# A change to a kernel

A Trainium2 kernel in Tile. Each change is traced through the code before it is run; then its result is given, and at the end why.

## The inputs

From the reference program:

~~~python
D_MODEL = 1024
BATCH = 1
SEQ = 128
DEPTH = 1
DEC_BATCH = 1
DEC_SEQ = 512
PAST_LEN = 128
GRID_W = 64
D_HYENA = 1024
N_HEADS = 16
HEAD_DIM = 64
D_ATTN = N_HEADS * HEAD_DIM
WIN_ROWS_MAX = 8
WIN_COLS = 16
FILTER_EMB = 33
FILTER_BANDS = (FILTER_EMB - 1) // 2
FILTER_HIDDEN = 64
DECAY_TARGET = 1e-2
FAST_DECAY_PCT = 0.3
SLOW_DECAY_PCT = 1.5
MIN_DECAY = math.log(DECAY_TARGET) / SLOW_DECAY_PCT
MAX_DECAY = math.log(DECAY_TARGET) / FAST_DECAY_PCT
DECAY_SHIFT = 0.05
LN_EPS = 1e-5
ALPHA = (2.0 * DEPTH) ** 0.25
BETA = (8.0 * DEPTH) ** -0.25
D_IN = 4 * D_HYENA + 4 * D_ATTN + 2 * D_MODEL
NEG_INF = -1e30
kernel_name = "hyena_natten_gated_deepnorm_step"
_drawn_inputs = setup_inputs
def setup_inputs(seed: int = 0) -> dict:
    key = jax.random.key(seed)
    ks = jax.random.split(key, 24)
    def nrm(k, shape, s):
        return jax.random.normal(k, shape, jnp.float32) * s
    return {
        "x_prompt": nrm(ks[0], (BATCH, SEQ, D_MODEL), 1.0),
        "x_sample": nrm(ks[1], (DEC_BATCH, DEC_SEQ, D_MODEL), 1.0),
        "c": nrm(ks[2], (DEC_BATCH, D_MODEL), 1.0),
        "cache_k": nrm(ks[3], (DEC_BATCH, DEPTH, PAST_LEN, N_HEADS, HEAD_DIM), 1.0),
        "cache_v": nrm(ks[4], (DEC_BATCH, DEPTH, PAST_LEN, N_HEADS, HEAD_DIM), 1.0),
        "c_ctx": nrm(ks[5], (D_MODEL,), 1.0),
        "w_ada": nrm(ks[6], (DEPTH, D_MODEL, 3 * D_MODEL), 0.5 * D_MODEL ** -0.5),
        "b_ada": nrm(ks[7], (DEPTH, 3 * D_MODEL), 0.02),
        "w_in": nrm(ks[8], (DEPTH, D_MODEL, D_IN), D_MODEL ** -0.5),
        "conv_w": nrm(ks[9], (DEPTH, 3, 3 * D_HYENA), 0.5),
        "conv_b": nrm(ks[10], (DEPTH, 3 * D_HYENA), 0.02),
        "filt_w1": nrm(ks[11], (DEPTH, FILTER_EMB, FILTER_HIDDEN), FILTER_EMB ** -0.5),
        "filt_b1": nrm(ks[12], (DEPTH, FILTER_HIDDEN), 0.1),
        "filt_w2": nrm(ks[13], (DEPTH, FILTER_HIDDEN, FILTER_HIDDEN), FILTER_HIDDEN ** -0.5),
        "filt_b2": nrm(ks[14], (DEPTH, FILTER_HIDDEN), 0.1),
        "filt_w3": nrm(ks[15], (DEPTH, FILTER_HIDDEN, 2 * D_HYENA), 0.1 * FILTER_HIDDEN ** -0.5),
        "filt_freq": 1.0 + nrm(ks[16], (DEPTH, 2, FILTER_HIDDEN), 0.1),
        "hyena_d": nrm(ks[17], (DEPTH, D_HYENA), 0.5),
        "rpb": nrm(ks[18], (DEPTH, N_HEADS, 2 * WIN_ROWS_MAX - 1, 2 * WIN_COLS - 1), 0.1),
        "w_bh": nrm(ks[19], (DEPTH, D_HYENA, D_MODEL), BETA * D_HYENA ** -0.5),
        "w_ba": nrm(ks[20], (DEPTH, D_ATTN, D_MODEL), BETA * D_ATTN ** -0.5),
        "w_out": nrm(ks[21], (DEPTH, D_MODEL, D_MODEL), BETA * D_MODEL ** -0.5),
        "ln_g": 1.0 + nrm(ks[22], (DEPTH, D_MODEL), 0.01),
        "ln_b": nrm(ks[23], (DEPTH, D_MODEL), 0.01),
    }
def setup_inputs(seed=0):
    import zlib
    import numpy as np
    out = dict(_drawn_inputs(seed))
    spreads = {}
    factors = {'c': 2.863,
     'cache_k': 8.0,
     'cache_v': 8.0,
     'conv_w': 3.017,
     'conv_b': 8.0,
     'filt_w1': 4.364,
     'filt_b1': 8.0,
     'filt_w2': 4.569,
     'filt_b2': 8.0,
     'filt_w3': 4.2,
     'filt_freq': 8.0,
     'hyena_d': 4.01,
     'rpb': 8.0,
     'w_bh': 3.058,
     'w_ba': 4.928,
     'w_out': 2.879,
     'ln_g': 5.65,
     'ln_b': 5.817}
    for name, (base, spread) in spreads.items():
        noise = np.random.default_rng([zlib.crc32(name.encode()), seed]).standard_normal(out[name].shape)
        drawn = base * np.exp(spread * noise) if base else spread * noise
        out[name] = __import__('jax').numpy.asarray(drawn.astype(out[name].dtype))
    for name, factor in factors.items():
        out[name] = (out[name] * factor).astype(out[name].dtype)
    return out
~~~

## The kernel

This version passes the check below. Parts that the changes do not touch are left out, as marked.

~~~python
import math
from contextlib import ExitStack
import numpy as np
import concourse.bass as bass
import concourse.tile as tile
from concourse import mybir
from concourse._compat import with_exitstack
F32 = mybir.dt.float32
F32R = mybir.dt.float32r
AF = mybir.ActivationFunctionType
ALU = mybir.AluOpType
PSUM = bass.MemoryType.PSUM
D = 1024
LP = 128
LS = 512
NK = 8
NT = 640
HALF = 320
PC = 0
SC = 128
# ... lines 21 to 26 left out
BIG = 1e30
T_Q, T_K, T_V, T_GA, T_MH, T_MA, T_BH, T_BA, T_WO = 32, 40, 48, 56, 64, 72, 80, 88, 96
# ... lines 29 to 35 left out
TWIN = ((0, 320), (320, 704), (320, 704), (704, 1024))
@with_exitstack
def tile_hyena_natten_step(ctx: ExitStack, tc: tile.TileContext, a, o):
    nc = tc.nc
    P = 128
    def f(ap):
        return ap.bitcast(F32)
# ... lines 43 to 48 left out
    def load_to(dst, src):
        ins = nc.sync.dma_start(dst, src)
        last[:] = [ins]
        if pinned[0]:
            tc.keep_in_program_order(ins)
    def weave(main, side, n_main, n_side):
        done, taken = 0, 0
        for _ in main:
            done += 1
            while taken * n_main < done * n_side:
                if next(side, StopIteration) is StopIteration:
                    break
                taken += 1
        for _ in side:
            pass
    def now(gen):
        while True:
            try:
                next(gen)
            except StopIteration as end:
                return end.value
    left, right = ctx.enter_context(ExitStack()), ctx.enter_context(ExitStack())
    const = left.enter_context(tc.tile_pool(name="const", bufs=1))
    wp = left.enter_context(tc.tile_pool(name="wp", bufs=2))
    yhp = left.enter_context(tc.tile_pool(name="yhp", bufs=1))
    hp = right.enter_context(tc.tile_pool(name="hp", bufs=1, side="right"))
    ps_mm = ctx.enter_context(tc.tile_pool(name="ps_mm", bufs=4, space=PSUM))
    ps_ax = ctx.enter_context(tc.tile_pool(name="ps_ax", bufs=4, space=PSUM))
    def aux(name):
        return ps_ax.tile([P, 512], F32, tag="aux", name=name)
    def acc(name):
        return ps_mm.tile([P, 512], F32, tag="mm", name=name)
    def split(dst_h, dst_l, src, eng=None):
        hi = nc.scalar.activation(dst_h, src, AF.Copy)
        return hi, (eng or nc.vector).tensor_tensor(dst_l, src, f(dst_h), op=ALU.subtract)
    def row(pool, tag, name, dt=F32, bufs=NK + 1, n=NT):
        return pool.tile([P, NT + 4 if tag == "yh" else NT], dt, tag=tag, bufs=bufs, name=name)[:, :n]
    out = {"x0": {}}
    dram = ctx.enter_context(tc.tile_pool(name="dram", bufs=1, space=bass.MemoryType.DRAM))
    yh_d, ya_d, mh_d, ma_d, yu_d = (dram.tile([NK, P, NT], F32, tag=t, name=t) for t in ("yh_d", "ya_d", "mh_d", "ma_d", "yu_d"))
    v_d = dram.tile([4, P, 1280], F32, tag="v_d", name="v_d")
    tok_d = dram.tile([16, P, NT], F32, tag="tok_d", name="tok_d")
    def load_pack(i):
        pack = const.tile([P, sum(n for _, n in PACKS[i])], F32, tag=f"pack{i}", name=f"pack{i}")
        load_to(pack[:], a[f"pack{i}"])
        c0 = 0
        for name, n in PACKS[i]:
            out[name] = pack[:, c0 : c0 + n]
            c0 += n
    load_pack(0)
    cc, sel = out["cc"], out["sel"]
    bss = const.tile([P, 2, NK], F32, tag="bss", name="bss")
    hH = hp.tile([P, NK, NT], F32R, tag="hH", name="hH")
    hL = hp.tile([P, NK, NT], F32R, tag="hL", name="hL")
    st = const.tile([P, NK, 32], F32, tag="st", name="st")
    early, raws, banks = {}, {}, {}
    def wraw(i):
        raws[i] = wp.tile([P, 1024], F32, tag="raw", name=f"raw{i}")
        load_to(raws[i][:], a["wall"][i])
    def wtile(i, eng=None, dst=None, width=P):
        if i in early:
            return early.pop(i)
        if i not in raws:
            wraw(i)
        if dst is None:
            wh = wp.tile([P, 1024], F32R, tag="wh", name=f"wh{i}")
            wl = wp.tile([P, 1024], F32R, tag="wl", bufs=3, name=f"wl{i}")
            dst = [wh[:]], [wl[:]]
        raw, n = raws.pop(i), 1024 // len(dst[0])
        if eng == "dma":
            (wh,), (wl,) = dst
            nc.scalar.activation(wl, raw[:], AF.Copy, scale=-1.0)
            nc.gpsimd.dma_start(wl, a["wall"][i], accum_op=ALU.add)
            nc.scalar.activation(wh, raw[:], AF.Copy)
        else:
            for j, (wh, wl) in enumerate(zip(*dst)):
                split(wh, wl, raw[:, n * j : n * j + n], eng)
        return [[w[c // n][:, c % n : c % n + width] for c in range(0, 1024, width)] for w in dst]
    def mm3(out, lh, ll, rh, rl, start=True, stop=True):
        nc.tensor.matmul(out, lh, rh, start=start, stop=False, skip_group_check=True)
        nc.tensor.matmul(out, lh, rl, start=False, stop=False, skip_group_check=True)
        nc.tensor.matmul(out, ll, rh, start=False, stop=stop, skip_group_check=True)
    def bank(i, ps_pair=None):
        return ps_pair or [acc(f"mm{i}_{hf}") for hf in range(2)]
    def accumulate(ps, w, k, xh, xl, lead=(0, 1, 2)):
        passes = (w[0], xh), (w[0], xl), (w[1], xh)
        for i in lead:
            wt, x = passes[i]
            for hf in range(2):
                nc.tensor.matmul(
                    ps[hf][:, :HALF], wt[k], x[:, hf * HALF : (hf + 1) * HALF],
                    start=(i == 0 and k == 0), stop=(i == lead[2] and k == NK - 1), skip_group_check=True,
                )
    def proj(i, xh=None, xl=None, eng=None, dst=None):
        if i in banks:
            return banks.pop(i)
        w = wtile(i, eng, dst)
        ps = bank(i)
        for k in range(NK):
            accumulate(ps, w, k, xh[k] if xh else hH[:, k], xl[k] if xl else hL[:, k])
            if k < NK - 1:
                yield
        return ps
# ... lines 152 to 154 left out
    hw = hy.enter_context(tc.tile_pool(name="hw", bufs=1, side="right"))
    hwa_stack = ctx.enter_context(ExitStack())
    hwa = hwa_stack.enter_context(tc.tile_pool(name="hwa", bufs=1))
    def temp(tag, name, bufs=1):
# ... lines 159 to 163 left out
    def sin_layer(n, fs, w, src, dst):
        ar = temp("e", f"arg{n}")[:n]
        kr = temp("plus", f"turns{n}")[:n]
        ps = [aux(f"ps_f{n}{hf}") for hf in range(2)]
# ... lines 168 to 216 left out
        def begin(i, dst=None, ps_pair=None):
# ... lines 218 to 223 left out
        spare = const.tile([P, 1], F32, tag="spare", name="spare")
# ... lines 225 to 277 left out
                w9 = hw.tile([P, 2, 1024], F32R, tag="X", name="w9")
# ... lines 279 to 291 left out
        raw = out["dft"]
# ... lines 293 to 296 left out
        for nd, src in ((ndH, dftH), (ndL, dftL)):
# ... lines 298 to 350 left out
        s2 = src(2)
# ... lines 352 to 379 left out
        pp = aux(f"fp{q}")
# ... lines 381 to 401 left out
        lo, hi = yield from proj(i, eng="dma")
# ... lines 403 to 414 left out
    CS = (slice(0, HALF), slice(HALF, NT))
    def gate(th, p, one=1.0):
        nc.vector.scalar_tensor_tensor(th, th, one, p[:, :HALF], op0=ALU.add, op1=ALU.mult)
    def gate_tile(i, dst, eng=None):
        ps = yield from proj(i, eng=eng)
        for p, cs in zip(ps, CS):
            nc.scalar.activation(dst[:, cs], p[:, :HALF], AF.Tanh, scale=0.5)
            gate(dst[:, cs], p)
# ... lines 423 to 460 left out
        X = hw.tile([P, 10, 256], F32, tag="X", name=f"X{q}")
# ... lines 462 to 481 left out
        pp = aux(f"p_X{q}")
# ... lines 483 to 555 left out
    def values(m, home=None):
        w = [wtile(T_V + 2 * m + i, "dma", width=256) for i in range(2)]
        ps = [acc(f"v{m}_{i}") for i in range(2)]
        def passes(k):
            wh, wl = w[k // 4][0][k % 4], w[k // 4][1][k % 4]
            return ((hH, wh, k == 0, False), (hL, wh, False, False), (hH, wl, False, k == NK - 1))
        for half in range(2):
            ks = range(4 * half, 4 * half + 4)
            for k in ks:
                for x, wk, first, last in passes(k):
                    for t in range(4):
                        nc.tensor.matmul(
                            ps[t // 2][:, t % 2 * 256 : t % 2 * 256 + 256], x[:, k, P * t : P * t + P], wk,
                            start=first and t % 2 == 0, stop=last, skip_group_check=True,
                        )
                yield
            if half:
                parts = [ps[0][:], ps[1][:]]
            else:
                pe = acc(f"ve{m}")
            for k in ks:
                for x, wk, first, last in passes(k):
                    nc.tensor.matmul(pe[:, :256], x[:, k, P * 4 :], wk, start=first, stop=last, skip_group_check=True)
            yield
        if home is None:
            v = out[f"v{m}"] = slot(m, "v", f"v{m}")
            for c, p in ((0, parts[0]), (512, parts[1]), (1024, pe[:, :256])):
                nc.scalar.activation(v[:, c : c + p.shape[-1]], p, AF.Copy)
        else:
            for i, p in enumerate(parts):
                v = hwa.tile([P, NG + 1], F32, tag="cv", bufs=2, name=f"v{m}_{i}")
                nc.scalar.activation(v[:, :512], p, AF.Copy)
                nc.scalar.activation(v[:, 512:640], pe[:, 128 * i : 128 * i + 128], AF.Copy)
                nc.sync.dma_start(home[m][:, 512 * i : 512 * i + 512], v[:, :512])
                nc.sync.dma_start(home[m][:, 1024 + 128 * i : 1152 + 128 * i], v[:, 512:640])
                if i == 0:
                    nc.sync.dma_start(o["new_v"][:, m * 256 : m * 256 + 256], v[:, :256])
            yield
            return
        nc.sync.dma_start(o["new_v"][:, m * 256 : m * 256 + 256], v[:, :256])
        yield
# ... lines 597 to 601 left out
    SUMS = ("t2", "t3", "t1", "t4")
    def token_sums(r):
# ... lines 604 to 609 left out
        def keep(name, t):
            at_ = 4 * SUMS.index(name) + 2 * r
            hi, lo = (row(yhp, "yh", f"{name}{r}{i}", F32R) for i in range(2))
# ... lines 613 to 615 left out
        nc.vector.tensor_tensor(a_, part(hH, 0, 1), part(hL, 0, 1), op=ALU.add)
        yield
        nc.vector.tensor_tensor(b_, part(hH, 0, 0), a_, op=ALU.subtract)
        nc.vector.tensor_tensor(b_, b_, part(hL, 0, 0), op=ALU.add)
# ... lines 620 to 622 left out
        nc.vector.tensor_tensor(a_, part(hH, 1, 1), a_, op=ALU.subtract)
        nc.vector.tensor_tensor(a_, a_, part(hL, 1, 1), op=ALU.add)
# ... lines 625 to 631 left out
        step(b_, 1, 0, ALU.subtract)
# ... lines 633 to 635 left out
    def braid(x, y):
        gens = [x, y]
        while gens:
            for g in list(gens):
                if next(g, StopIteration) is StopIteration:
# ... lines 641 to 643 left out
    def chain(*gens):
        for g in gens:
            yield from g
    with tc.manual_schedule(engines={mybir.EngineType.PE, mybir.EngineType.DVE, mybir.EngineType.Activation}):
        prologue()
    tc.keep_in_program_order(last[0])
    head = quarter_head(0)
    next(head)
    dft_consts()
    weave(head, filter_spectrum(0), 2 + NK, N_FILTER)
    pinned[0] = False
    sums = chain(token_sums(0), token_sums(1))
    def along(main, side, every):
        for i, _ in enumerate(main):
            if i % every == 0:
                next(side, None)
            yield
    for q in range(3):
        weave(along(chain(quarter_head(q + 1), quarter_tail(q), values((2, 3, 1)[q], v_d)), sums, 6),
              chain(long_conv(q), braid(long_conv_back(q), filter_spectrum(q + 1))), 6 * NK + N_VALUES, N_CONV + N_BACK + N_FILTER)
    ident = out["ident"]
    def rows(h):
        return slice(64 * h, 64 * h + 64)
    def blk(b, n):
        return slice(LP + 64 * b, LP + 64 * (b + n))
    PS_ = slice(PC, PC + LP)
    SLOT = dict(q=NT, ql=NT, k=896, kl=896, v=5 * 256)
    def slot(j, tag, name, dt=F32):
        pool = out["slots_l" if j % 2 == 0 else "slots_q" if tag[0] == "q" else "slots_r"]
        return pool.tile([P, SLOT[tag]], dt, tag=tag, name=name)
    def whole(t):
# ... lines 675 to 681 stand in the diff
        parts = (
            ((slice(256, 576), slice(0, HALF)),) if hf else
            ((slice(0, 128), slice(0, 128)), (slice(128, 256), slice(192, 320)), (slice(576, NT), B7))
# ... lines 685 to 700 stand in the diff
        parts = (
            ((slice(128, 192), whole, src[:, :64]), (slice(320, 832), heads_of, two(src[:, 64:HALF]))) if hf else
            ((slice(704, 768), whole, src[:, B7]), (slice(0, 128), whole, src[:, B01]), (KP, whole, src[:, PS_]))
        )
        for cs, shape, x in parts:
            nc.scalar.activation(shape(k[:, cs]), x, AF.Copy, scale=sign)
        if not hf:
# ... lines 708 to 723 stand in the diff
        yield from quarter_tail(3)
# ... lines 725 to 734 stand in the diff
    def attention_setup():
        nonlocal at, sp, tp
        hy.close()
        sp = ac.enter_context(tc.tile_pool(name="sp", bufs=1, side="right"))
        tp = left.enter_context(tc.tile_pool(name="tp", bufs=1))
# ... lines 740 to 759 stand in the diff
        load_to(tm[:], a["bias"][hd])
        return tm
    def score(dst, j, qs, ks):
        q, ql, k, kl = (out[f"{t}{j}"] for t in ("q", "ql", "k", "kl"))
        for i, (x, y) in enumerate(((q, k), (ql, k), (q, kl))):
            for h in range(2):
                nc.tensor.matmul(dst[h], x[rows(h), qs], y[rows(h), ks], start=i == 0, stop=i == 2, skip_group_check=True)
    def scores(j, b, s):
# ... lines 768 to 808 stand in the diff
        nc.tensor.matmul(dst, lhs, rhs, start=start, stop=stop, skip_group_check=True)
    head = {}
    def block_scores(n, s):
        j, b = divmod(n, 4)
        if b == 0:
            cv = at.tile([P, P], F32, tag="cacheV", bufs=2, name=f"cv{j}")
            load_to(cv[:], a["cv"][:, j * P : j * P + P])
# ... lines 816 to 852 stand in the diff
            for h in range(2):
                lhs = head[j]["cv"][:, rows(h)] if t is None else val(j, t, h)
                pvm(o_[rows(h)], lhs, head[j]["t", b][h][:, i * P : i * P + P], i == 0, i == 2)
        gated(j, o_, *((slice(192 + P * b, 320 + P * b),) if b < 3 else (slice(576, NT), B7)))
    def prompt_values(j, o_):
        for h in range(2):
            pvm(o_[rows(h)], val(j, 0, h), head[j]["t", 2][h][:, 384:], True, True)
        gated(j, o_, PS_)
    def tiled(i):
        ns = [n for n in (2 * i, 2 * i + 1) if n < 4 * NK]
        ss = {n: [aux(f"s{n}_{h}") for h in range(2)] for n in ns} or {0: [aux(f"ov{i}_{h}") for h in range(2)]}
        spare = [t[:, 384:] for n, pair in ss.items() if n % 4 or not ns for t in pair]
        for n in ns:
            block_scores(n, ss[n])
        for n in (2 * i - 4, 2 * i - 3):
            if n >= 0:
                block_values(n, spare.pop(0))
        j, b = divmod(2 * i - 4, 4)
        if b == 2 and j >= 0:
            if not spare:
# ... lines 873 to 885 stand in the diff
            yield
            if 0 < i < 17:
                turned(i)
# ... lines 889 to 896 stand in the diff
            return lambda i, k: tok[name][i][k // 2][:, HALF * (k % 2) : HALF * (k % 2) + HALF]
        i0, j = int(name[1]) - 1, int(name[2]) - 1
        return lambda i, k: (hH, hL)[i][:, 4 * i0 + k, CS[j]]
# ... lines 900 to 995 stand in the diff
            return slot(0, ("q", "ql", "k", "kl")[i], f"yhs{i}", F32R)[:, :NT]
        return row(yhp, "yh", f"yhs{i}", F32R)[:] if i < 13 else row(tp, "tr", f"yhs{i}", F32R, 4)[:]
    yhH, yhL, yraw = [], [], {}
    def yh_raw(n):
        if n not in (4, 5):
            if n % 2 == 0:
                out["stage"] = slot(0, "v", f"yhraw{n}")
            yraw[n] = out["stage"][:, NT * (n % 2) : NT * (n % 2) + NT]
        else:
            yraw[n] = slot(1, ("q", "ql")[n % 2], f"yhraw{n}")[:]
        load_to(yraw[n], yh_d[n])
    def yh_split(n):
# ... lines 1008 to 1047 stand in the diff
        yh_split(n)
        if n in (3, 4):
            yh_raw(n + 3)
    mp = tail.enter_context(tc.tile_pool(name="mp", bufs=1, side="right"))
    lp = left.enter_context(tc.tile_pool(name="lp", bufs=1))
    yaHs, yaLs = (hp.tile([P, NK, NT], F32R, tag=t, name=f"ya_{t}") for t in ("hH", "hL"))
    yaH, yaL = ([t[:, n] for n in range(NK)] for t in (yaHs, yaLs))
    gbc = lp.tile([P, 2, D], F32, tag="gbc", name="gbc")
    def gate_rows():
        for k in range(NK):
            raw = slot(k % 2, "v", f"gate{k}")[:, :D]
            load_to(raw, a["wgate"][k])
            yield
            for c in range(2):
                s_ = st[:, k, c : c + 1]
                if k == 0:
                    ins = nc.vector.tensor_scalar_mul(gbc[:, c], raw, s_)
                else:
                    ins = nc.vector.scalar_tensor_tensor(gbc[:, c], raw, s_, gbc[:, c], op0=ALU.mult, op1=ALU.add)
                if c == 0:
                    tc.keep_in_program_order(ins)
    wo = {}
    def wo_row(t, i, n):
        return lp.tile([P, D], F32R, tag=f"{t}{i}", name=f"{t}{i}_{n}")[:]
    def out_weight(k):
        raw = wp.tile([P, D], F32, tag="raw", name=f"wo{k}")
        load_to(raw[:], a["wall"][T_WO + k])
        if k < 4:
            wh, wl = (wo_row(t, k, T_WO + k) for t in ("woh", "wol"))
        else:
            if k < 6:
                wh = slot(k - 4, "v", f"woh{k}", F32R)[:, :D]
            else:
                wh = wp.tile([P, D], F32R, tag="wh", name=f"woh{k}")[:]
            if k == 5:
                wl = wp.tile([P, D], F32R, tag="raw", name="wol5")[:]
            else:
                wl = wp.tile([P, D], F32R, tag="wl", bufs=3, name=f"wol{k}")[:]
        wo[k] = wh, wl
        split(wh, wl, raw[:])
    def mixed(src, n, tag, bufs):
        th = row(mp, tag, f"{tag}{n}", bufs=bufs)
        load_to(th[:], src[n])
        return th
    side = gate_rows()
    mhs = []
    for n in range(NK):
        ps = now(proj(T_BH + n, yhH, yhL, dst=[[wo_row(t, 0, T_BH + n)] for t in ("woh", "wol")] if n == 2 else None))
        wraw(T_BH + n + 2)
        th = mixed(mh_d, n, "mh", NK)
        mhs.append(th)
        for p, cs in zip(ps, CS):
            gate(th[:, cs], p)
        raw = slot(1, ("q", "ql")[n % 2], f"yaraw{n}")
# ... lines 1102 to 1107 left out
    def gate_bias():
        quarter = lp.tile([P, 1], F32R, tag="quarter", name="quarter")
        nc.scalar.activation(quarter[:], eps[:], AF.Copy, scale=0.0, bias=0.25)
        b0 = wp.tile([P, D], F32, tag="raw", name="b0")
        load_to(b0[:], a["rows"][0:1].to_broadcast([P, D]))
        for c in range(2):
            for c0, n in ((0, 384), (384, 384), (768, 256)):
                cs = slice(c0, c0 + n)
                gt = out["slots_r"].tile([P, 2, 384], F32R, tag="kl" if (c0 // 384 + c) % 2 else "k", name="gt")
# ... lines 1117 to 1122 left out
    for n in range(NK):
        ps = now(proj(T_BA + n, yaH, yaL))
        if n < NK - 2:
            wraw(T_BA + n + 2)
        th = mixed(ma_d, n, "ma", 3)
        for p, cs in zip(ps, CS):
# ... lines 1129 to 1142 left out
        c0 = PC if t == 0 else SC + (t - 1) * P
# ... lines 1144 to 1148 left out
        for part in parts:
# ... lines 1150 to 1166 left out
        for i, (src, c, n) in enumerate(ps):
# ... lines 1168 to 1175 left out
        ins = nc.vector.reciprocal(mv[:, 2:3], mv[:, 2:3])
# ... lines 1177 to 1195 left out
        ps = out_tile(t, ((0, 512), (512, 256), (768, 256)) if t == 4 else ())
# ... lines 1197 to 1224 left out
        for i, fn in enumerate((np.cos, np.sin)):
# ... lines 1226 to 1238 left out
    return np.roll(t.reshape(8, 8, 8, 1024).transpose(1, 0, 2, 3), 1, axis=0).reshape(512, 1024)
# ... lines 1240 to 1249 left out
    wall = np.concatenate(
        [ktiles(w_in[:, : 48 * 128]), w_v, ktiles(w_in[:, 56 * 128 :]), ktiles(g["w_bh"][0]), ktiles(g["w_ba"][0]), g["w_out"][0].reshape(8, 128, 1024)], axis=0)
# ... lines 1252 to 1262 left out
    bias = np.full((16, 128, 1024), -BIG, np.float32)
# ... lines 1264 to 1267 left out
    spans = (
        (0, 24, 64, np.maximum(qc - 8, 0)), (320, 16, 0, qc), (576, 16, 128, qc - 16), (832, 24, 0, 8 + np.minimum(qc - 8, 0)),
    )
    for c, w, b0, lo in spans:
# ... lines 1272 to 1281 left out
        wall=wall, convw=convw, hyd=g["hyena_d"][0].reshape(8, 128).T,
        fw1=g["filt_w1"][0], fw2=np.concatenate([w2, w2], axis=1), fw3=np.concatenate([w3, w3], axis=0),
        fs1=np.stack([b1, fr[0]], axis=1), fs2=np.concatenate([fs2, fs2], axis=0),
        bias=bias, ck=ck, cv=g["cache_v"][0, 0].reshape(128, 1024),
# ... lines 1286 to 1288 left out
    for i, parts in enumerate(PACKS):
        pack, c0 = np.zeros((128, sum(n for _, n in parts)), np.float32), 0
# ... lines 1291 to 1313 left out
~~~

## The check

Each version is built for the chip and then run in the instruction-level simulator with its race detector on. The run must end, and the outputs must be finite and agree with the reference within bounds. A version can fail by a data race, a semaphore race, a deadlock, NaN or inf, wrong values, a read of memory that it has not written, or a refusal by the build. The simulator fills memory that was never written with NaN and refuses most reads of bytes that still belong to an earlier tile. Tile gives a tile its slot at its first write; tiles of one tag take their slots in the order in which the code first writes them, while other ready work may be reordered; a deadlock over slots is found when the kernel is built.

## Change 1, to the kernel above

~~~diff
--- before.py
+++ after.py
@@ -675,7 +675,9 @@
         return t
     def heads_of(t):
         return two(t)[:, :, :P]
-    def q_half(j, hf, src):
+    def at_once(fn):
+        fn()
+    def q_half(j, hf, src, then=at_once):
         if f"q{j}" not in out:
             out[f"q{j}"], out[f"ql{j}"] = [slot(j, t, f"{t}{j}", F32R) for t in ("q", "ql")]
         q, ql = out[f"q{j}"], out[f"ql{j}"]
@@ -685,16 +687,18 @@
         )
         for cs, ss in parts:
             nc.scalar.activation(q[:, cs], src[:, ss], AF.Copy, scale=0.125)
-        for cs, ss in parts:
-            nc.vector.scalar_tensor_tensor(ql[:, cs], src[:, ss], 0.125, f(q[:, cs]), op0=ALU.mult, op1=ALU.subtract)
+        def lows():
+            for cs, ss in parts:
+                nc.vector.scalar_tensor_tensor(ql[:, cs], src[:, ss], 0.125, f(q[:, cs]), op0=ALU.mult, op1=ALU.subtract)
+        then(lows)
     def queries(j):
-        for hf, p in enumerate((yield from proj(T_Q + j))):
+        for hf, p in enumerate((yield from proj(T_Q + j, eng="dma"))):
             q_half(j, hf, p[:, :HALF])
         yield
     def cached_keys(j):
         raw = out[f"ck{j}"] = const.tile([P, 196], F32, tag="pack1", name=f"ck{j}")[:, :P]
         load_to(raw, a["ck"][j])
-    def k_half(j, hf, src, sign=1.0):
+    def k_half(j, hf, src, sign=1.0, then=at_once):
         if f"k{j}" not in out:
             out[f"k{j}"], out[f"kl{j}"] = [slot(j, t, f"{t}{j}", F32R) for t in ("k", "kl")]
         k, kl = out[f"k{j}"], out[f"kl{j}"]
@@ -708,16 +712,18 @@
             kp = const.tile([P, P], F32, tag="kp", name=f"kp{j}")[:]
             nc.scalar.activation(kp, src[:, PS_], AF.Copy, scale=sign)
             nc.sync.dma_start(o["new_kT"][j], kp)
-        for cs, shape, x in parts:
-            nc.vector.scalar_tensor_tensor(shape(kl[:, cs]), x, sign, f(shape(k[:, cs])), op0=ALU.mult, op1=ALU.subtract)
-        if not hf:
             raw = out[f"ck{j}"]
             nc.scalar.activation(heads_of(k[:, 192:704]), raw.unsqueeze(1).to_broadcast([P, 2, P]), AF.Copy)
-            for cs in (slice(192, 320), slice(448, 576)):
-                nc.vector.tensor_tensor(kl[:, cs], raw, f(k[:, cs]), op=ALU.subtract)
+        def lows():
+            for cs, shape, x in parts:
+                nc.vector.scalar_tensor_tensor(shape(kl[:, cs]), x, sign, f(shape(k[:, cs])), op0=ALU.mult, op1=ALU.subtract)
+            if not hf:
+                for cs in (slice(192, 320), slice(448, 576)):
+                    nc.vector.tensor_tensor(kl[:, cs], raw, f(k[:, cs]), op=ALU.subtract)
+        then(lows)
     def keys(j):
         cached_keys(j)
-        for hf, p in enumerate((yield from proj(T_K + j))):
+        for hf, p in enumerate((yield from proj(T_K + j, eng="dma"))):
             k_half(j, hf, p[:, :HALF])
         yield
     def hand_over():
@@ -725,10 +731,19 @@
         hwa_stack.close()
         out["slots_l"] = left.enter_context(tc.tile_pool(name="slots_l", bufs=1))
         out["slots_q"] = left.enter_context(tc.tile_pool(name="slots_q", bufs=1))
-        yield from chain(queries(0), keys(0), values(0), queries(1))
+        yield from chain(values(0), queries(0), keys(0))
         out["slots_r"] = left.enter_context(tc.tile_pool(name="slots_r", bufs=1))
+        yield from chain(queries(1), keys(1))
         reload_values(1)
-        yield from keys(1)
+        load_pair(0)
+        yield from gate_a(0)
+        load_pair(1)
+        for g in range(AHEAD):
+            if g == 1:
+                sum1(0)
+            high(g)
+            low(g)
+        yield from gate_a(1)
     tail = ctx.enter_context(ExitStack())
     ac = ctx.enter_context(ExitStack())
     edges, biases = {}, {}
@@ -740,20 +755,34 @@
         homes = iter([(tp, "tr", 4)] * 4 + [(sp, "tr", 3)] * 3 + [(yhp, "yh", NK + 1)])
         at = ac.enter_context(tc.tile_pool(name="at", bufs=1, side="right"))
         for name in SUMS:
+            if name == "t1":
+                biases[0] = [bias_tile(h) for h in range(2)]
             for r in range(2):
                 for i in range(2):
                     pool, tag, bufs = (yhp, "yh", NK + 1) if r == 0 else next(homes)
                     t = row(pool, tag, f"{name}_{r}{i}", F32R, bufs)
                     tok[name][i].append(t)
                     load_to(f(t), tok_d[4 * SUMS.index(name) + 2 * r + i])
-            yield
-        biases[0] = [bias_tile(h) for h in range(2)]
+        spare.extend(sp.tile([P, HALF], F32, tag=f"yu{i}", name=f"yu{i}")[:] for i in range(2))
         for b, c in ((0, 0), (3, 320)):
             for h in range(2):
                 edges[b, h] = at.tile([P, 384], F32, tag=f"edge{b}{h}", name=f"edge{b}{h}")
                 nc.gpsimd.memset(edges[b, h][:, c : c + 64], 0.0)
         yield
     at = sp = tp = None
+    queue, time = [], [0]
+    spare = [f(t[:, k, HALF:]) for t in (hH, hL) for k in range(4)]
+    def later(fn, n=1):
+        queue.append((time[0] + n, fn))
+    def tick():
+        time[0] += 1
+        due = [fn for t, fn in queue if t <= time[0]]
+        queue[:] = [x for x in queue if x[0] > time[0]]
+        for fn in due:
+            fn()
+    def drain():
+        while queue:
+            tick()
     tok = {t: [[], []] for t in SUMS}
     def bias_tile(hd):
         tm = at.tile([P, 1024], F32, tag="tm", bufs=4, name=f"tm{hd}")
@@ -768,41 +797,78 @@
         lo, hi = KWIN[b]
         score([t[:, : hi - lo] for t in s], j, blk(2 * b, 2), slice(lo, hi))
     LIVE = (slice(64, 384), slice(0, 384), slice(0, 384), slice(0, 320))
-    def probs(j, b, s, tm):
-        lo, hi = TWIN[b]
-        res = []
-        for h in range(2):
-            p = edges[b, h] if b in (0, 3) else at.tile([P, 384], F32, tag="p", bufs=5, name=f"p{j}_{h}_{b}")
-            pv = p[:, LIVE[b]]
-            sm = at.tile([P, 3], F32, tag="sm", bufs=8, name=f"sm{j}_{h}_{b}")
-            ins = nc.vector.tensor_tensor_reduce(
-                pv, s[h][:, : hi - lo], tm[h][:, lo:hi], -1.0, 3.0e38, ALU.add, ALU.min, accum_out=sm[:, 0:1]
-            )
-            if j < 2 and h == 0:
-                tc.keep_in_program_order(ins)
-            nc.scalar.activation(pv, pv, AF.Exp, scale=-1.0, bias=sm[:, 0:1], accum_out=sm[:, 1:2])
-            nc.vector.reciprocal(sm[:, 2:3], sm[:, 1:2])
-            nc.gpsimd.tensor_scalar_mul(pv, pv, sm[:, 2:3])
-            res.append(p)
-        return res
+    def probs(ns, ss):
+        sm = at.tile([P, 3, 6], F32, tag="sm", bufs=3, name=f"sm{ns[0]}")
+        todo = []
+        for i, n in enumerate(ns):
+            j, b = divmod(n, 4)
+            lo, hi = TWIN[b]
+            ps = [
+                edges[b, h] if b in (0, 3) else at.tile([P, 384], F32, tag="p", bufs=5, name=f"p{j}_{h}_{b}") for h in range(2)
+            ]
+            head[j][b] = ps
+            todo += [(ps[h][:, LIVE[b]], ss[n][h][:, : hi - lo], head[j]["tm"][h][:, lo:hi], 2 * i + h) for h in range(2)]
+        j, b = divmod(ns[0], 4)
+        pp = at.tile([P, 2, P], F32, tag="p", bufs=5, name=f"pp{j}") if b == 0 else None
+        head[j].setdefault("pp", pp)
+        def reduced(part):
+            def run():
+                for pv, s_, t_, c in part:
+                    nc.vector.tensor_tensor_reduce(
+                        pv, s_, t_, -1.0, 3.0e38, ALU.add, ALU.min, accum_out=sm[:, 0, c : c + 1]
+                    )
+            return run
+        def powers(part):
+            def run():
+                for pv, _, _, c in part:
+                    nc.scalar.activation(
+                        pv, pv, AF.Exp, scale=-1.0, bias=sm[:, 0, c : c + 1], accum_out=sm[:, 1, c : c + 1]
+                    )
+            return run
+        def prompt(stage):
+            def run():
+                for h in range(2):
+                    s_, c = ss[ns[0]][h][:, 384:512], 4 + h
+                    if stage == 0:
+                        nc.vector.tensor_reduce(sm[:, 0, c : c + 1], s_, axis=mybir.AxisListType.X, op=ALU.max, negate=True)
+                    else:
+                        nc.scalar.activation(
+                            pp[:, h], s_, AF.Exp, scale=1.0, bias=sm[:, 0, c : c + 1], accum_out=sm[:, 1, c : c + 1]
+                        )
+            return run
+        def scaled():
+            n = 6 if b == 0 else 4
+            nc.vector.reciprocal(sm[:, 2, :n], sm[:, 1, :n])
+            for pv, _, _, c in todo:
+                nc.gpsimd.tensor_scalar_mul(pv, pv, sm[:, 2, c : c + 1])
+            for h in range(2 if b == 0 else 0):
+                nc.gpsimd.tensor_scalar_mul(pp[:, h], pp[:, h], sm[:, 2, 4 + h : 5 + h])
+        later(reduced(todo[:2]))
+        later(powers(todo[:2]), 2)
+        later(reduced(todo[2:]), 2)
+        if b == 0:
+            later(prompt(0), 2)
+            later(prompt(1), 3)
+        later(powers(todo[2:]), 3)
+        later(scaled, 5)
     CHUNKS = (
         ((2, 128), (1, 0), (None, 256)),
         ((2, 0), (3, 256), (None, 128)),
         ((3, 0), (4, 256), (None, 128)),
         ((4, 128), (1, 256), (None, 0)),
     )
-    def transposed(j, b, ps, pp=None):
+    def transposed(j, b, ps, pp, delay):
         res = []
+        def copied(ptS, pt, n):
+            later(lambda: nc.scalar.activation(ptS[:, :n], pt[:, :n], AF.Copy), delay)
         for h in range(2):
             pt = aux(f"pt{j}_{h}_{b}")
             for i, (_, c) in enumerate(CHUNKS[b]):
                 nc.tensor.transpose(pt[:, i * P : i * P + P], ps[h][:, c : c + P], ident)
-            n = 384
             if pp is not None:
                 nc.tensor.transpose(pt[:, 384:], pp[:, h], ident)
-                n = 512
             ptS = at.tile([P, 512], F32, tag="pts", bufs=4, name=f"pts{j}_{h}_{b}")
-            nc.scalar.activation(ptS[:, :n], pt[:, :n], AF.Copy)
+            copied(ptS, pt, 384 if pp is None else 512)
             res.append(ptS)
         return res
     def pvm(dst, lhs, rhs, start, stop):
@@ -816,37 +882,19 @@
             head[j] = dict(cv=cv, tm=biases.pop(j))
             score([t[:, 384:512] for t in s], j, slice(0, LP), KP)
         scores(j, b, s)
-    def block_probs(n, s):
-        j, b = divmod(n, 4)
-        st_ = head[j]
-        if b == 0:
-            pp = st_["pp"] = at.tile([P, 2, P], F32, tag="p", bufs=5, name=f"pp{j}")
-            sm = at.tile([P, 3, 2], F32, tag="smp", bufs=2, name=f"smp{j}")
-            for h in range(2):
-                nc.vector.tensor_reduce(
-                    sm[:, 0, h : h + 1], s[h][:, 384:512], axis=mybir.AxisListType.X, op=ALU.max, negate=True
-                )
-                nc.scalar.activation(
-                    pp[:, h], s[h][:, 384:512], AF.Exp, scale=1.0, bias=sm[:, 0, h : h + 1], accum_out=sm[:, 1, h : h + 1]
-                )
-        st_[b] = probs(j, b, s, st_["tm"])
-        if b == 0:
-            nc.vector.reciprocal(sm[:, 2], sm[:, 1])
-            for h in range(2):
-                nc.gpsimd.tensor_scalar_mul(pp[:, h], pp[:, h], sm[:, 2, h : h + 1])
-        if b == 1 and j + 1 < NK:
-            biases[j + 1] = [bias_tile(2 * j + 2 + h) for h in range(2)]
     def val(j, t, h):
         c = 256 * t + P * (j % 2) + 64 * h
         return out[f"v{j // 2}"][:, c : c + 64]
     def gated(j, o_, *spans):
-        yo = tp.tile([P, P], F32, tag="yo", bufs=3, name=f"yo{j}")
-        c0 = 0
-        for cols in spans:
-            n = cols.stop - cols.start
-            nc.vector.tensor_tensor(yo[:, c0 : c0 + n], out[f"sg{j}"][:, cols], o_[:, c0 : c0 + n], op=ALU.mult)
-            (nc.scalar if j == 7 else nc.sync).dma_start(ya_d[j][:, cols], yo[:, c0 : c0 + n])
-            c0 += n
+        def run():
+            yo = tp.tile([P, P], F32, tag="yo", bufs=3, name=f"yo{j}")
+            c0 = 0
+            for cols in spans:
+                n = cols.stop - cols.start
+                nc.vector.tensor_tensor(yo[:, c0 : c0 + n], out[f"sg{j}"][:, cols], o_[:, c0 : c0 + n], op=ALU.mult)
+                (nc.scalar if j == 7 else nc.sync).dma_start(ya_d[j][:, cols], yo[:, c0 : c0 + n])
+                c0 += n
+        later(run, 3)
     def block_values(n, o_):
         j, b = divmod(n, 4)
         for i, (t, _) in enumerate(CHUNKS[b]):
@@ -873,13 +921,15 @@
                 spare.append(aux(f"op{j}")[:, 384:])
             prompt_values(j, spare.pop(0))
             del head[j]
-        for n in ns:
-            block_probs(n, ss[n])
+        if ns:
+            probs(ns, ss)
+            if ns[0] % 4 == 0 and ns[0] // 4 + 1 < NK:
+                biases[ns[0] // 4 + 1] = [bias_tile(2 * (ns[0] // 4) + 2 + h) for h in range(2)]
     def turned(i):
         for n in (2 * i - 2, 2 * i - 1):
             j, b = divmod(n, 4)
             st_ = head[j]
-            st_["t", b] = transposed(j, b, st_[b], st_["pp"] if b == 2 else None)
+            st_["t", b] = transposed(j, b, st_[b], st_["pp"] if b == 2 else None, 1 + n % 2)
     def attend(j):
         for i in range(2 * j, 2 * j + 2 if j < 7 else 2 * j + 4):
             tiled(i)
@@ -889,8 +939,8 @@
                 yield
     N_ATT = 4
     def gate_a(j):
-        out[f"sg{j}"] = sg = at.tile([P, NT], F32, tag="sg", bufs=2, name=f"sg{j}") if j else row(yhp, "yh", "sg0")
-        yield from gate_tile(T_GA + j, sg[:])
+        out[f"sg{j}"] = sg = at.tile([P, NT], F32, tag="sg", bufs=2, name=f"sg{j}")
+        yield from gate_tile(T_GA + j, sg[:], "dma")
         yield
     def operand(name):
         if name in tok:
@@ -900,96 +950,129 @@
     ORDER = ("b11", "t2", "t3", "t1", "b21", "t4", "b22")
     RING = ("wh", "wl", "wl", "wh", "wl")
     SIGN = (1.0, -1.0)
-    made = {}
-    def prepared(i0, i1):
+    AHEAD = 4
+    made, sums_, rings = {}, {}, {}
+    def load_pair(p):
+        if p >= len(pairs):
+            return
+        i0, i1 = pairs[p]
         wall = a["wall"]
-        for i in (i0, i1):
-            wraw(i)
-        ra, rb = raws.pop(i0), raws.pop(i1)
+        ra = wp.tile([P, 1024], F32, tag="raw", name=f"ra{p}")
+        rb = sp.tile([P, 1024], F32, tag="rb", bufs=2, name=f"rb{p}")
+        s2 = sp.tile([P, 512], F32, tag="s", bufs=3, name=f"s2_{p}")[:]
+        load_to(ra[:], wall[i0])
+        load_to(rb[:], wall[i1])
+        load_to(s2, wall[i0][:, :512])
         a11, a12, s3, a22 = (r[:, 512 * h : 512 * h + 512] for r in (ra, rb) for h in range(2))
+        nc.gpsimd.dma_start(s2, wall[i1][:, :512], accum_op=ALU.add)
         nc.gpsimd.dma_start(s3, wall[i1][:, 512:], accum_op=ALU.add)
-        s1, s2 = (sp.tile([P, 512], F32, tag="s", bufs=2, name=f"s{j}_{i0}")[:] for j in (1, 2))
-        load_to(s2, wall[i0][:, :512])
-        nc.gpsimd.dma_start(s2, wall[i1][:, :512], accum_op=ALU.add)
-        src = {0: a11, 1: s1, 2: s2, 3: s3, 4: a12, 5: a22, 6: s1}
+        sums_[p] = [a11, None, s2, s3, a12, a22, None]
+    def sum1(p):
+        s_ = sums_[p]
+        s_[1] = s_[6] = sp.tile([P, 512], F32, tag="s", bufs=3, name=f"s1_{p}")[:]
+        nc.vector.tensor_tensor(s_[1], s_[2], s_[5], op=ALU.add)
+    def sum6(p):
+        s_ = sums_[p]
+        nc.vector.tensor_tensor(s_[6], s_[4], s_[6], op=ALU.add)
+    def high(g):
+        if g < 7 * len(pairs):
+            tag = RING[g % 5]
+            made[g] = wp.tile([P, 2, 512], F32R, tag=tag, bufs=2 if tag == "wh" else 3, name=f"wb{g}")
+            nc.scalar.activation(made[g][:, 0], sums_[g // 7][g % 7], AF.Copy)
+    def low(g):
+        if g < 7 * len(pairs):
+            nc.vector.tensor_tensor(made[g][:, 1], sums_[g // 7][g % 7], f(made[g][:, 0]), op=ALU.subtract)
+    def ring(name, *ids):
+        n = rings[name] = rings.get(name, -1) + 1
+        return spare[ids[n % len(ids)]]
+    def new_c():
+        return ring("c", 1, 2, 3, 4)
+    def pair_tile(p, use):
+        ps = {}
+        def post(j, dst):
+            if j == 0:
+                ps["u"] = ring("u", 0)
+                nc.scalar.activation(ps["u"], dst, AF.Copy)
+            elif j == 1:
+                nc.vector.tensor_tensor(ps["u"], ps["u"], dst, op=ALU.subtract)
+            elif j == 4:
+                use(0, 0, dst)
+            else:
+                c = ps["c"] = ps["c"] if j == 3 else new_c()
+                nc.vector.tensor_tensor(c, dst, c if j == 3 else ps["u"], op=ALU.add)
+                if j != 2:
+                    later(lambda: use(*{3: (1, 1), 5: (1, 0), 6: (0, 1)}[j], c))
         for j in range(7):
-            if j == 1:
-                nc.vector.tensor_tensor(s1, s2, a22, op=ALU.add)
-            elif j == 3:
-                nc.vector.tensor_tensor(s1, a12, s1, op=ALU.add)
-            n = len(made)
-            w = made[i0, j] = wp.tile([P, 2, 512], F32R, tag=RING[n % 5], bufs=2 if RING[n % 5] == "wh" else 3, name=f"wb{i0}_{j}")
-            split(w[:, 0], w[:, 1], src[j])
-            yield
-    coming = None
-    def halfrow(tag, bufs, name):
-        return sp.tile([P, HALF], F32, tag=tag, bufs=bufs, name=name)[:]
-    def pair_tile(i0, i1, use):
-        while (i0, 0) not in made:
-            next(coming)
-        for _ in range(4 if i0 == pairs[0][0] else 0):
-            next(coming)
-        ps = {}
-        for j in range(7):
+            g = 7 * p + j
             if j < 4:
-                ps["xyvz"[j]] = acc(f"sp{i0}_{j}")[:, :HALF]
+                ps["xyvz"[j]] = acc(f"sp{p}_{j}")[:, :HALF]
             dst, x = ps["xyvzxvz"[j]], operand(ORDER[j])
             for k in range(4):
-                wh, wl = (made[i0, j][:, i, P * k : P * k + P] for i in range(2))
+                wh, wl = (made[g][:, i, P * k : P * k + P] for i in range(2))
                 for i, (wk, xi) in enumerate(((wh, 0), (wh, 1), (wl, 0))):
                     nc.tensor.matmul(
                         dst, wk, x(xi, k), start=j < 4 and k == 0 and i == 0, stop=k == 3 and i == 2, skip_group_check=True,
                     )
                 if k == 1:
+                    tick()
+                    t = g + AHEAD + 1
+                    if t < 7 * len(pairs) and t % 7 in (1, 6):
+                        (sum1 if t % 7 == 1 else sum6)(t // 7)
+                    high(g + AHEAD)
                     yield
-            if j == 0:
-                u = halfrow("u", 1, f"u{i0}")
-                nc.scalar.activation(u, dst, AF.Copy)
-            elif j == 1:
-                nc.vector.tensor_tensor(u, u, dst, op=ALU.subtract)
-            elif j == 4:
-                use(0, 0, dst)
-            else:
-                if j != 3:
-                    c = halfrow("c", 4, f"c{j}_{i0}")
-                nc.vector.tensor_tensor(c, dst, c if j == 3 else u, op=ALU.add)
-                if j != 2:
-                    use(*{3: (1, 1), 5: (1, 0), 6: (0, 1)}[j], c)
-            next(coming, None)
-            yield
-    def queries_keys(j):
+            tick()
+            low(g + AHEAD)
+            later(lambda j=j, dst=dst: post(j, dst))
+            if j == 3:
+                load_pair(p + 2)
+            yield
+    def queries_keys(p, j):
         cached_keys(j)
-        return pair_tile(T_Q + j, T_K + j, lambda i, hf, src: k_half(j, hf, src, -1.0) if i else q_half(j, hf, src))
-    def gates_a(j):
+        return pair_tile(p, lambda i, hf, src: k_half(j, hf, src, -1.0, later) if i else q_half(j, hf, src, later))
+    def gates_a(p, j):
         def use(i, hf, src):
-            if (i, hf) == (1, 1):
-                for n in (j, j + 1):
-                    out[f"sg{n}"] = at.tile([P, NT], F32, tag="sg", bufs=2, name=f"sg{n}")
+            if f"sg{j + i}" not in out:
+                out[f"sg{j + i}"] = at.tile([P, NT], F32, tag="sg", bufs=2, name=f"sg{j + i}")
             sg = out[f"sg{j + i}"][:, CS[hf]]
             nc.scalar.activation(sg, src, AF.Tanh, scale=0.5)
-            gate(sg, src, SIGN[i])
-        return pair_tile(T_GA + j, T_GA + j + 1, use)
-    def mix(m):
-        t0, dst = (T_MH, mh_d) if m < 4 else (T_MA, ma_d)
-        n0 = 2 * (m % 4)
+            later(lambda: gate(sg, src, SIGN[i]))
+        return pair_tile(p, use)
+    def mix(p, m):
+        dst, n0 = mh_d if m < 4 else ma_d, 2 * (m % 4)
         def use(i, hf, src):
-            th = halfrow("c", 4, f"th{m}") if hf == i == 0 else src
+            th = new_c() if hf == i == 0 else src
             nc.scalar.activation(th, src, AF.Tanh, scale=0.5 * SIGN[i])
             nc.scalar.dma_start(dst[n0 + i][:, CS[hf]], th)
-        return pair_tile(t0 + n0, t0 + n0 + 1, use)
-    def gates_h(m):
+        return pair_tile(p, use)
+    def gates_h(p, m):
         yu = {}
-        for i, hf in ((1, 1), (0, 0), (1, 0), (0, 1)):
-            yu[i, hf] = halfrow("yu", 3, f"yur{m}{i}{hf}")
+        def fetch(i, hf):
+            yu[i, hf] = ring("yu", 7, 8, 9)
             load_to(yu[i, hf], yu_d[2 * m + i][:, CS[hf]])
         def use(i, hf, src):
-            th = halfrow("th", 2, f"th{m}{i}{hf}")
+            th = ring("th", 5, 6)
             nc.scalar.activation(th, src, AF.Tanh, scale=0.5)
-            gate(th, src, SIGN[i])
-            nc.vector.tensor_tensor(th, th, yu[i, hf], op=ALU.mult)
-            nc.gpsimd.dma_start(yh_d[2 * m + i][:, CS[hf]], th)
-        return pair_tile(24 + 2 * m, 25 + 2 * m, use)
+            def rest():
+                gate(th, src, SIGN[i])
+                nc.vector.tensor_tensor(th, th, yu[i, hf], op=ALU.mult)
+                nc.gpsimd.dma_start(yh_d[2 * m + i][:, CS[hf]], th)
+                if (i, hf) == (1, 1):
+                    fetch(0, 1)
+            later(rest)
+        for i, hf in ((1, 1), (0, 0), (1, 0)):
+            fetch(i, hf)
+        return pair_tile(p, use)
     N_PAIR = 14
+    HEADS = ("h0 m0", "q2 h1 m1", "q3 m2 a2", "q4 h2 m3", "q5 m4 a4", "q6 h3 m5", "q7 a6", "m6 m7")
+    MAKE = dict(a=gates_a, h=gates_h, q=queries_keys, m=mix)
+    def tiles_of(item):
+        n = int(item[1:])
+        return {
+            "a": (T_GA + n, T_GA + n + 1), "h": (24 + 2 * n, 25 + 2 * n), "q": (T_Q + n, T_K + n),
+            "m": ((T_MH if n < 4 else T_MA) + 2 * (n % 4), (T_MH if n < 4 else T_MA) + 2 * (n % 4) + 1),
+        }[item[0]]
+    items = [item for h in HEADS for item in h.split()]
+    pairs = [tiles_of(item) for item in items]
     weave(hand_over(), chain(long_conv(3), long_conv_back(3), attention_setup()), 4 * NK + N_VALUES, N_CONV + N_BACK + 1)
     def yh_home(i):
         if i < 4:
@@ -1008,40 +1091,35 @@
         yhH.append(yh_home(2 * n))
         yhL.append(yh_home(2 * n + 1))
         split(yhH[n], yhL[n], yraw[n])
-    def last_pair(main):
-        for i, _ in enumerate(main):
-            if i == 0:
-                for n in range(2):
-                    yh_raw(n)
-                    yh_split(n)
-            elif i == 5:
-                wraw(T_BH)
-                yh_raw(2)
-                yh_raw(3)
-                wraw(T_BH + 1)
-            yield
-    HEADS = ("a0 h0", "q2 h1 m0", "q3 m1 a2", "q4 h2 m2", "q5 m3 a4", "q6 h3 m4", "q7 m5 a6", "m6 m7")
-    MAKE = dict(a=gates_a, h=gates_h, q=queries_keys, m=mix)
-    def tiles_of(item):
-        n = int(item[1:])
-        return {
-            "a": (T_GA + n, T_GA + n + 1), "h": (24 + 2 * n, 25 + 2 * n), "q": (T_Q + n, T_K + n),
-            "m": ((T_MH if n < 4 else T_MA) + 2 * (n % 4), (T_MH if n < 4 else T_MA) + 2 * (n % 4) + 1),
-        }[item[0]]
-    pairs = [tiles_of(item) for h in HEADS for item in h.split()]
-    coming = chain(*(prepared(*p) for p in pairs))
     def mains(j):
         if j in (3, 5):
             reload_values((j + 1) // 2)
-        items = HEADS[j].split()
-        for item in items:
-            made_by = MAKE[item[0]](int(item[1:]))
-            yield from last_pair(made_by) if item == "m7" else made_by
-    with tc.manual_schedule(engines={mybir.EngineType.PE}):
+        p = sum(len(h.split()) for h in HEADS[:j])
+        for item in HEADS[j].split():
+            yield from MAKE[item[0]](p, int(item[1:]))
+            p += 1
+    with tc.manual_schedule(engines={mybir.EngineType.PE, mybir.EngineType.DVE, mybir.EngineType.Activation}):
         for j in range(8):
-            weave(mains(j), attend(j), N_PAIR * len(HEADS[j].split()), N_ATT if j < 7 else N_ATT + 3)
+            side, n_main, n_side = attend(j), N_PAIR * len(HEADS[j].split()), N_ATT if j < 7 else N_ATT + 3
+            done = taken = 0
+            for _ in mains(j):
+                done += 1
+                while taken * n_main < done * n_side:
+                    if next(side, StopIteration) is StopIteration:
+                        break
+                    taken += 1
+            for _ in side:
+                drain()
+        drain()
     ac.close()
     pinned[0] = True
+    for n in range(2):
+        yh_raw(n)
+        yh_split(n)
+    wraw(T_BH)
+    yh_raw(2)
+    yh_raw(3)
+    wraw(T_BH + 1)
     for n in range(4, 6):
         yh_raw(n)
     for n in range(2, NK):
~~~

### Trace

1. The diff, hunk by hunk.
   - `q_half`, `k_half`: the low-part DVE writes move into `lows`, run by `then` (at once, or via `later`). Tags q, ql, k, kl.
   - `queries`, `keys`: `proj` with `eng="dma"`. Tags raw, wh, wl.
   - `hand_over`: new order, plus `load_pair(0)`, `gate_a(0)`, `load_pair(1)`, `high`/`low` for g = 0..3, then `gate_a(1)`. Tags raw, rb, s, wh, wl, mm, sg.
   - `attention_setup`: one yield; two `yu` tiles appended to `spare`.
   - `queue`, `later`, `tick`, `drain`: trace-time delays.
   - `probs`, `transposed`, `gated`, `tiled`, `turned`: delayed DVE/ACT work on aux banks, p, sm, pts, yo.
   - `gate_a`: sg always from `at`.
   - `pair_tile` and its users: global weight index g, rings over `spare`.
   - Last loop: weave inlined; DVE and Activation join `manual_schedule`. `last_pair` is removed and its loads move behind it.

2. `then`. With the default `at_once` the low writes follow the high writes as before. In `queries_keys`, `later` is given; `lows` closes over per-call names `parts`, `src`, `q`, `ql`. For i=1, hf=0, `src` is c from the j=5 or j=6 post. Does c survive? `new_c` cycles spare 1..4, with at most four new ones per pair of 14 ticks. Posts 2, 4, 5, 6 run at ticks 7, 11, 13, 15 of a pair, so reuse comes at least ten ticks later, while `lows` is two ticks after the post. Closed by `ring("c", 1, 2, 3, 4)`.

3. `spare` lies over `f(t[:, k, HALF:])`, k = 0..3, of hH and hL. Does `operand` read these? "b11" reads k 0..3 at CS[0]; "b21" reads 4..7 at CS[0]; "b22" reads 4..7 at CS[1]. None is k 0..3 at CS[1]. Full projections of hH end with `gate_a(1)`, so the area is free after that in code order.

4. `at` and `sp` are None until `attention_setup`. Before `load_pair(0)`, `hand_over` has `values(0)` (2 × 5 + 1 = 11 yields) and four projections of 8 yields, 43 in all, plus whatever `quarter_tail(3)` yields. The weave's count is `4 * NK + N_VALUES`; `N_VALUES` is not printed. If it is 11, the side reaches its last step by the 43rd main yield, so `sp` is set when `load_pair(0)` begins.

5. Weight tiles in `hand_over`. The pool is `wp` with bufs=2, so tag raw has two slots, wh two, wl three (`bufs=3`). First writes in code order from `load_pair(0)`:
   - raw: `ra0` (load_pair 0), raw56 (`gate_a(0)`, T_GA = 56), `ra1` (load_pair 1), raw57 (`gate_a(1)`).
   - wh: wh56, wb0, wb3, wh57. `RING` gives g=0 and g=3 tag wh.
   - wl: wl56, wb1, wb2, wl57, then wb4 inside the first pair.

   Question: do raw57 and wh57 find slots?

6. raw first. raw56 is released once its wh56 and wl56 activations are done, so `ra1` can follow it. `ra0` stays: `a11, a12, s3, a22` are views, and `sums_[p] = [a11, None, s2, s3, a12, a22, None]` makes a12 (the second half of `ra0`) the source of g=4 and an input of `sum6(0)`. In `hand_over` only g = 0..3 are made, so `ra0` is still to be read by `high(4)`, `low(4)` and `sum6(0)`, all emitted in `pair_tile(0, ...)`. `ra1` holds pair 1's a11 and a12, needed from g=7 on. Both raw slots are therefore held when raw57 needs one.

7. Can other work free `ra0` before raw57 is written, given that ready work may be reordered? The reader `high(4)` first-writes wb4, tag wl. The tag's order puts wl57 before wb4. wl57's first write is `nc.scalar.activation(wl, raw[:], AF.Copy, scale=-1.0)` in the "dma" branch of `wtile`, which reads raw57. So raw57 waits for `ra0`; `ra0` waits for `high(4)`; `high(4)` waits for wl57 to have been first written; wl57 waits for raw57. The cycle closes.

8. wh shows a second cycle. wb0 and wb3 fill both wh slots, and their last readers are the matmuls of g=0 and g=3. The g=0 matmul first-writes acc `sp0_0`, tag mm, which comes after the two mm banks of `gate_a(1)` in code order. Those are first written by matmuls reading wh57, and wh57 waits for wb0 or wb3.

9. Could `gate_a(1)` bypass `wtile`? `banks` and `early` could supply tile 57 only if the prologue, whose lines are left out, stored it. That would hold a bank or weight tile from the prologue through all the quarters, and the printed `hand_over` treats tile 57 as an ordinary projection with `"dma"`. No printed line puts 57 into either. `raws` likewise: the printed `wraw` calls name other indices.

10. The steady pair ring, for comparison. `high(g + AHEAD)` takes the slot of g−1 (wh: 0, 3, 5, 8; wl: 1, 2, 4, 6, 7, 9), whose matmuls are already emitted. This fits five slots exactly, but leaves no room for a whole projection in between, which is what `gate_a(1)` is.

11. Remaining places.
   - mm banks in pairs: x of pair p+1 takes y's slot (read by post 1), y takes x's, v and z follow posts 5 and 6. No inversion.
   - Attention: `yield` after `turned(i)` is inside the `if`, so head 0 has 3 steps and head 7 has 7. In head 7 steps come every 4 ticks; `scaled` is due after 5, while its `turned` is two steps, 8 ticks, later. The copies (at most 2 ticks) precede `block_values` 4 ticks later.
   - `yu`: (0,1) is fetched after (1,1) is used, and the ring of three returns to that same slot.
   - GpSimd operations in `scaled` are SBUF only; PSUM reads stay on DVE and ACT, as the Trainium skill's PSUM page requires (GpSimd cannot touch PSUM).
   - Space in `sp`: rb adds 8 KiB, s adds 2 KiB and yu 2.5 KiB, while the ten removed 1.25 KiB half rows take off 12.5 KiB, so growth there is nil.

12. Weighing. Steps 6 to 8 give two slot cycles around `gate_a(1)` after `high(0..3)` and `load_pair(1)`, holding on every schedule under the tag order, and found when the kernel is built, before any simulation. Nothing else traced fails earlier. The one reservation is the unseen prologue lines that fill `early` and `banks`. The forecast is a deadlock over the raw, wl and wh slots.

Verdict before the run: it deadlocks (chance of passing: 6 in 100).

### Result

The version deadlocked.

~~~text
DeadlockException: Deadlock detected!
Tile v2_6082 (needed by I-6083, InstDMACopy from kernel.py::50) is waiting for a slot of tag 'v' of pool 'slots_l' (bufs=1); all of that tag's slots are held by v0_3889.
Tile rb2_4610 (needed by I-4613, InstDMACopy from kernel.py::50) is waiting for a slot of tag 'rb' of pool 'sp' (bufs=2); all of that tag's slots are held by rb0_4330, rb1_4400.
Tile tm4_4921 (needed by I-4922, InstDMACopy from kernel.py::50) is waiting for a slot of tag 'tm' of pool 'at' (bufs=4); all of that tag's slots are held by tm0_4108, tm1_4110, tm2_4525, tm3_4527.
Tile ck3_5481 (needed by I-5482, InstDMACopy from kernel.py::50) is waiting for a slot of tag 'pack1' of pool 'const' (bufs=1); all of that tag's slots are held by ck2_4869.
Tile cv2_5497 (needed by I-5498, InstDMACopy from kernel.py::50) is waiting for a slot of tag 'cacheV' of pool 'at' (bufs=2); all of that tag's slots are held by cv0_4501, cv1_4885.
Tile v3_7298 (needed by I-7299, InstDMACopy from kernel.py::50) is waiting for a slot of tag 'v' of pool 'slots_r' (bufs=1); all of that tag's slots are held by v1_4327.
Tile raw57_4422 (needed by I-4423, InstDMACopy from kernel.py::50) is waiting for a slot of tag 'raw' of pool 'wp' (bufs=2); all of that tag's slots are held by ra0_4329, ra1_4399.
If the tiles on a line above must be live at the same time, raise bufs= for their tag or give some of them another tag.
  line 1383, in kernel: with tile.TileContext(nc, schedule_with_timeline_sim=True) as tc:
~~~

## Trying a fix

Steps 6 and 7 found this cycle: raw57_4422 waits for tag raw, whose two slots are held by ra0_4329 and ra1_4399. gate_a(1) must precede load_pair(1) and high(0..3). The p ring has another inversion: its five slots cannot hold a second pp before turned, under pinned engines.

~~~diff
--- before.py
+++ after.py
@@ -738,4 +738,5 @@
         load_pair(0)
         yield from gate_a(0)
+        yield from gate_a(1)
         load_pair(1)
         for g in range(AHEAD):
@@ -744,5 +745,4 @@
             high(g)
             low(g)
-        yield from gate_a(1)
     tail = ctx.enter_context(ExitStack())
     ac = ctx.enter_context(ExitStack())
@@ -805,10 +805,10 @@
             lo, hi = TWIN[b]
             ps = [
-                edges[b, h] if b in (0, 3) else at.tile([P, 384], F32, tag="p", bufs=5, name=f"p{j}_{h}_{b}") for h in range(2)
+                edges[b, h] if b in (0, 3) else at.tile([P, 384], F32, tag="p", bufs=4, name=f"p{j}_{h}_{b}") for h in range(2)
             ]
             head[j][b] = ps
             todo += [(ps[h][:, LIVE[b]], ss[n][h][:, : hi - lo], head[j]["tm"][h][:, lo:hi], 2 * i + h) for h in range(2)]
         j, b = divmod(ns[0], 4)
-        pp = at.tile([P, 2, P], F32, tag="p", bufs=5, name=f"pp{j}") if b == 0 else None
+        pp = at.tile([P, 2, P], F32, tag="pp", bufs=2, name=f"pp{j}") if b == 0 else None
         head[j].setdefault("pp", pp)
         def reduced(part):
@@ -888,5 +888,5 @@
     def gated(j, o_, *spans):
         def run():
-            yo = tp.tile([P, P], F32, tag="yo", bufs=3, name=f"yo{j}")
+            yo = tp.tile([P, P], F32, tag="yo", bufs=2, name=f"yo{j}")
             c0 = 0
             for cols in spans:
~~~

Tile 57 now reuses tile 56's raw slot, and ra1, wb0 and wb3 follow released tiles. At tiled(2), pp0, two b=2 tiles, two new b=1 tiles and pp1 make six; four p slots and two pp slots hold them, so scaled cannot block the DVE before turned(2). The space is level: p gives 1.5 KiB, yo 0.5 KiB, pp takes 2 KiB. Faults in the unseen lines or the new pinned order remain possible. Chance of passing: 66 in 100.

The patched version was refused by the build.

~~~text
DOES NOT COMPILE: [INTERNAL_ERROR] [NCC_INLA001] Unhandled exception with message: === BIR verification failed ===
Reason: Instruction output is consumed by FP32r matmult I-224 but is not rounded to FP32r
Instruction: I-4551
Opcode: Activation
Instruction Source: (Activation: I-4551)Source Kernel "kernel:"File "kernel.py",line 995
Output index: 0
Argument AP:
Access Pattern: [[5120,128],[1,320]]
Offset: 320
Memory Location: {hH_85}@SB<0,188384>(128x20480)#Internal DebugInfo: <hH_85||[128, 8, 640]>
[cut]
~~~

### A second try, on top of the first

The first try's slot faults are gone; the deadlock had hidden this refusal. I-4551 is an Activation whose output starts at element 320 of hH_85 and has 320 elements per partition: spare[0], so most likely the copy into ps["u"]. I-224 is an FP32r matmul that reads hH, and the copy writes unrounded F32 through f(). The line of the change is spare = [f(t[:, k, HALF:]) ...]. The c and th rows at 1 to 6 have the same slip. Rounding them would lose bits, so compute-written rows need F32 tiles. DMA-written yu rows may lie in hH: load_to(f(t), tok_d[...]) fills F32R tiles likewise. Seven own rows exceed the space, but c needs only two: its values are used before the second next new_c. One rb buffer pays for three added rows.

~~~diff
--- before.py
+++ after.py
@@ -764,5 +764,5 @@
                     tok[name][i].append(t)
                     load_to(f(t), tok_d[4 * SUMS.index(name) + 2 * r + i])
-        spare.extend(sp.tile([P, HALF], F32, tag=f"yu{i}", name=f"yu{i}")[:] for i in range(2))
+        spare.extend(sp.tile([P, HALF], F32, tag=f"half{i}", name=f"half{i}")[:] for i in range(5))
         for b, c in ((0, 0), (3, 320)):
             for h in range(2):
@@ -959,5 +959,5 @@
         wall = a["wall"]
         ra = wp.tile([P, 1024], F32, tag="raw", name=f"ra{p}")
-        rb = sp.tile([P, 1024], F32, tag="rb", bufs=2, name=f"rb{p}")
+        rb = sp.tile([P, 1024], F32, tag="rb", bufs=1, name=f"rb{p}")
         s2 = sp.tile([P, 512], F32, tag="s", bufs=3, name=f"s2_{p}")[:]
         load_to(ra[:], wall[i0])
@@ -987,10 +987,10 @@
         return spare[ids[n % len(ids)]]
     def new_c():
-        return ring("c", 1, 2, 3, 4)
+        return ring("c", 9, 10)
     def pair_tile(p, use):
         ps = {}
         def post(j, dst):
             if j == 0:
-                ps["u"] = ring("u", 0)
+                ps["u"] = ring("u", 8)
                 nc.scalar.activation(ps["u"], dst, AF.Copy)
             elif j == 1:
@@ -1048,8 +1048,8 @@
         yu = {}
         def fetch(i, hf):
-            yu[i, hf] = ring("yu", 7, 8, 9)
+            yu[i, hf] = ring("yu", 0, 1, 2)
             load_to(yu[i, hf], yu_d[2 * m + i][:, CS[hf]])
         def use(i, hf, src):
-            th = ring("th", 5, 6)
+            th = ring("th", 11, 12)
             nc.scalar.activation(th, src, AF.Tanh, scale=0.5)
             def rest():
~~~

Every ACT or DVE result of u, c and th now lies in an F32 tile; only DMA writes the hH rows. Three added rows cost 3.75 KiB, one rb buffer returns 4 KiB. rb of pair p is last read by low(7p+5), emitted at g=7p+1, and sum1(p+1) first reads the next at g=7p+3, so the pinned order has no cycle. The risk is a later fault that the refusal hid. Chance of passing: 72 in 100.

The patched version passed the check.

The patched version passed the check, so both reported faults are gone; it was not run on a chip. It cures them and keeps the change, but gives up making g = 0..3 before `gate_a(1)`, the second rb buffer, the third yo and two c rows. The first try's "must precede load_pair(1) and high(0..3)" is stricter than the slots ask: with raw57 loaded inside it and with this `RING`, `gate_a(1)` has to come before `load_pair(1)` and before `high(3)`, since with wb0 alone in front of it wh57 could take wh56's slot. The pp tag was not run alone. "Seven own rows exceed the space" is unproven. "sum1(p+1) first reads the next" is false: the accumulate into `s3` reads rb earlier.

## Why change 1 failed

The slot cycle is decided by the rule under "The check" that tiles of one tag are first written in code order. In the kernel before change 1 the first gates went through `prepared` as pair "a0", so no whole projection stood between prepared pieces. With both gates first, `ra0` alone holds a raw slot for the pairs, and no prepared weight holds a wh slot, when the second gate needs one of each.

The second fault has another rule, which the build's message gives for an Activation: an ACT or DVE result written into a tile that an FP32r matmul reads must be rounded to FP32r; the DMA-written yu rows passed in hH without it. The `f()` view changes the type of the access and not the tile it lies in, so an area that is free in code order may still be closed to F32 results. Before the change `halfrow` gave each such value an F32 tile of its own in `sp`.

On a chip. The build stops while the instructions are being ordered, so no program exists and nothing reaches a chip.

The trace in hindsight. Steps 6 and 7 decided it, with the very holders that the message names.

Step 2 is false in "the j=5 or j=6 post": by the dict in `post`, i=1, hf=0 comes from post 5 alone, and post 6 gives (0, 1), which goes to `q_half`. Its conclusion stands.

Step 3 asked only whether `operand` still reads the `spare` area. It missed that ACT and DVE write unrounded F32 there, which the build refused once the deadlock was gone.

Step 11 is false in "two steps, 8 ticks, later": after `tiled(i)` come `turned(i)`, `tiled(i+1)` and then `turned(i+1)`, which reads those probabilities, so three steps, 12 ticks. Its conclusion stands. It left out the p ring, where six tiles fall on five slots at `tiled(2)`; no run tested that alone.

Step 12 is false in "the raw, wl and wh slots": wl is short of no slot, since wl57 takes wl56's; wl matters only by its order.

The wh cycle of step 8 follows from the code, but the message does not list it (not run alone); the patched version lacks it.

Step 9 rested on left-out lines; the tile `raw57_4422` settles that 57 was not preloaded. Step 4 assumed that `N_VALUES` is 11; the tiles rb0 and rb1 in the message show that `sp` was set in time.

To carry over. When prefetched tiles of a later stage are written before an earlier projection that uses the same tags, list each tag's first writes in code order and check that a slot is free, or that at least one holder's last reader can be issued, before the projection's own tile needs a slot. When scratch is laid over a matmul operand, check also that the build lets its type be written there.
